# A change to a kernel

A Trainium2 kernel in raw Bass. Each change is traced through the code before it is run; then its result is given, and at the end why.

## The inputs

From the reference program:

~~~python
D_MODEL = 1024
BATCH = 1
SEQ = 512
DEPTH = 1
NSA_HEADS = 16
NSA_KV_GROUPS = 4
NSA_Q_PER_GROUP = NSA_HEADS // NSA_KV_GROUPS
NSA_HEAD_DIM = 64
CMP_BLOCK = 32
CMP_STRIDE = 16
CMP_HIDDEN = 4 * NSA_HEAD_DIM
SEL_BLOCK = 64
SEL_TOPK = 8
WINDOW = 512
Q_BLOCK = 64
SSM_D_INNER = 2 * D_MODEL
SSM_HEAD_DIM = 64
SSM_HEADS = SSM_D_INNER // SSM_HEAD_DIM
SSM_GROUPS = 4
SSM_STATE = 128
SSM_CONV = 4
SSM_CHUNK = 128
FFN_HIDDEN = 2816
FFN_CONV = 3
Q_W = NSA_HEADS * NSA_HEAD_DIM
KV_W = NSA_KV_GROUPS * NSA_HEAD_DIM
NSA_GATE_W = 3 * NSA_HEADS
SSM_BC_W = SSM_GROUPS * SSM_STATE
SSM_XBC_W = SSM_D_INNER + 2 * SSM_BC_W
IN_SIZES = (Q_W, KV_W, KV_W, KV_W, KV_W, KV_W, KV_W, NSA_GATE_W, SSM_D_INNER, SSM_XBC_W, SSM_HEADS, D_MODEL, D_MODEL)
IN_W = Q_W + 6 * KV_W + NSA_GATE_W + SSM_D_INNER + SSM_XBC_W + SSM_HEADS + 2 * D_MODEL
EPS = 1e-6
NEG_INF = -1e30
kernel_name = 'hybrid_nsa_ssd_convglu_block'
~~~

The reference program's inputs, by name, type and shape:

~~~text
x: float32 [1, 512, 1024]
norm1_w: float32 [1, 1024]
w_in: float32 [1, 1024, 9808]
nsa_q_gain: float32 [1, 64]
nsa_k_gain: float32 [1, 3, 64]
cmp_pe_k: float32 [1, 32, 64]
cmp_pe_v: float32 [1, 32, 64]
cmp_wk1: float32 [1, 2048, 256]
cmp_wk2: float32 [1, 256, 64]
cmp_wv1: float32 [1, 2048, 256]
cmp_wv2: float32 [1, 256, 64]
ssm_conv_w: float32 [1, 4, 3072]
ssm_conv_b: float32 [1, 3072]
ssm_dt_bias: float32 [1, 32]
ssm_a_log: float32 [1, 32]
ssm_d: float32 [1, 32]
ssm_norm_w: float32 [1, 2048]
w_proj_a: float32 [1, 1024, 1024]
w_proj_b: float32 [1, 2048, 1024]
w_out: float32 [1, 1024, 1024]
norm2_w: float32 [1, 1024]
ffn_w_up: float32 [1, 1024, 5632]
ffn_conv_w: float32 [1, 3, 5632]
ffn_conv_b: float32 [1, 5632]
ffn_w_down: float32 [1, 2816, 1024]
~~~

## The kernel

This version passes the check below. Parts that the changes do not touch are left out, as marked.

~~~python
from contextlib import ExitStack
import concourse.bass as bass
from concourse import mybir
F32 = mybir.dt.float32
F32R = mybir.dt.float32r
I32 = mybir.dt.int32
ALU = mybir.AluOpType
ACT = mybir.ActivationFunctionType
AX = mybir.AxisListType
ds = bass.ds
P = 128
T = 512
NT = T // P
D = 1024
KD = D // P
G = 4
R = 4
DH = 64
NH = G * R
NC = (T - 32) // 16 + 1
# ... lines 21 to 23 left out
F = 2816
FB = F // P
# ... lines 26 to 33 left out
FW2, FBI, N1, N2, SN = 0, 44, 88, 96, 104
PRE_BLOCKS = 9
GROUP_BLOCKS = 14
# ... lines 37 to 39 left out
U_MRG = B_MRG = U_GAT + GATE_BLOCKS - 4
U_OUT, B_OUT = U_MRG + 3 * KD, B_MRG + 2 * KD
U_UP, B_UP = U_OUT + KD, B_OUT + KD
# ... lines 43 to 49 stand in the diff
    def value(self):
        return self.base + self.k if self.i is None else self.i * self.per + (self.base + self.k)
    def done(self, ins):
        ins.then_inc(self.sem, 1)
        self.k += 1
    def fence(self):
        self.eng.wait_ge(self.sem, self.value())
    def loop(self, i, per):
        self.base, self.k, self.i, self.per = self.base + self.k, 0, i, per
    def end(self, trips):
        assert self.k == self.per, (self.k, self.per)
        self.base, self.k, self.i = self.base + trips * self.per, 0, None
def wait_alone(eng, sem, value, passed):
    eng.wait_ge(sem, value)
    eng.sem_inc(passed, 1)
def program(nc, io, out, spill):
    with ExitStack() as ctx:
        def sb(name, shape, dt=F32, c=ctx):
            return c.enter_context(nc.sbuf_tensor(name, shape, dt))
        def bank(name):
            return ctx.enter_context(nc.psum_tensor(name, [P, 512], F32))
        def sem(name):
            return ctx.enter_context(nc.semaphore(name))
# ... lines 73 to 76 left out
        pcol = sb("pcol", [P, 3, P])
        stat = sb("stat", [P, NT])
        rstd = sb("rstd", [P, 32])
# ... lines 80 to 84 left out
        ph1 = ExitStack()
# ... lines 86 to 99 left out
        kcT = sb("kcT", [P, G, 32], c=ph1)
# ... lines 101 to 117 left out
        sq = sb("sq", [P, NT, P], c=ph1)
        ss = sb("ss", [P, 4, 8], c=ph1)
# ... lines 120 to 126 stand in the diff
        cs = sb("cs", [P, NT, R, 32], c=ph1)
        cstat = sb("cstat", [P, 3, NT * R], c=ph1)
        WID = 1280
        off = {3: 0, 2: 512, 1: 896, 0: 1152}
        negmx = [sb(f"negmx{i}", [P, NT], c=ph1) for i in range(2)]
        rsum = [sb(f"rsum{i}", [P, NT], c=ph1) for i in range(2)]
# ... lines 133 to 139 stand in the diff
        amask = [sb(f"amask{i}", [P, 4, P], c=ph1) for i in range(2)]
        Ldec = [sb(f"Ldec{i}", [P, 4, P], c=ph1) for i in range(2)]
# ... lines 142 to 156 left out
        zs = piece_c[:, :].rearrange("p (c t) -> p c t", c=NT)
# ... lines 158 to 162 left out
        mT = hT
# ... lines 164 to 166 left out
        ph3 = ExitStack()
        h2T = [sb("h2T_hi", [P, KD, T], F32R, ph3), sb("h2T_lo", [P, KD, T], F32R, ph3)]
        x1 = sb("x1", [P, NT, D], c=ph3)
        xres = sb("xres", [P, NT, D], c=ph3)
        ochan = [sb(f"ochan{i}", [P, T], c=ph3) for i in range(2)]
        otok = [sb(f"otok{i}", [P, NT, P], c=ph3) for i in range(2)]
        otile = [sb(f"otile{i}", [P, NT, P], c=ph3) for i in range(2)]
        u_rw = sb("u_raw", [P, 2 * T], c=ph3)
# ... lines 175 to 180 stand in the diff
        tb = [bank("t0"), bank("t1")]
        s0, s1, s2, ob = bank("s0"), bank("s1"), bank("s2"), bank("ob")
        w_loaded = [sem("w_loaded0"), sem("w_loaded1")]
        w_hi, w_lo, mm_done, g_rel = sem("w_hi"), sem("w_lo"), sem("mm_done"), sem("g_rel")
        x_loaded, p_loaded, c_loaded = sem("x_loaded"), sem("p_loaded"), sem("c_loaded")
        sp_passed, dve_passed = sem("sp_passed"), sem("dve_passed")
        const_ready, prow_zero = sem("const_ready"), sem("prow_zero")
        t_fill, t_rel = sem("t_fill"), sem("t_rel")
        act_seq, dve_seq, pool_seq = sem("act_seq"), sem("dve_seq"), sem("pool_seq")
        pcol_ready, sumsq, xn_ready, h_hi, h_lo = (sem(n) for n in (
            "pcol_ready", "sumsq", "xn_ready", "h_hi", "h_lo"))
        sp_in, sp_exp, sp_u, sp_ln, ea_log, adt_ready = (sem(n) for n in (
            "sp_in", "sp_exp", "sp_u", "sp_ln", "ea_log", "adt_ready"))
        dec_ready, hid_ready, kc_ready, gates_ready = (sem(n) for n in (
            "dec_ready", "hid_ready", "kc_ready", "gates_ready"))
        tokn_ready, gcopy_ready = sem("tokn_ready"), sem("gcopy_ready")
        s_fill, s_rel, c_sub, c_exp, pc_ready = (sem(n) for n in (
# ... lines 198 to 204 stand in the diff
        xdt_ready, state_ready, yz_ready, ysq_done, yn_rstd, yn_ready = (sem(n) for n in (
            "xdt_ready", "state_ready", "yz_ready", "ysq_done", "yn_rstd", "yn_ready"))
        bar = [sem("phase1_over"), sem("phase2_over"), sem("pre_over")]
# ... lines 208 to 218 stand in the diff
        K_TOK, K_BACK, K_CMP, K_XZ, K_BT, K_ST, K_YO, K_Y = 0, 4, 12, 42, 50, 52, 55, 58
# ... lines 220 to 224 left out
        def _(sp):
            def load(u, slot, parts):
                if not isinstance(u, int) or u >= 2:
                    if isinstance(u, int):
                        sp.wait_ge(w_lo, u - 1)
# ... lines 230 to 275 left out
                load(s + (U_GAT - 4), slot, halves(slot, w_in_cols(s * P + C_GA)))
# ... lines 277 to 284 stand in the diff
            y_back(0)
# ... lines 286 to 355 left out
        def _(pe):
# ... lines 357 to 359 left out
            def transposes(tau, par, pieces):
                fill(tau)
                for dst, src in pieces:
                    n = src.shape[0]
                    last = nc.tensor.transpose(dst, src, ident[0:n, 0:n])
                last.then_inc(t_fill, 1)
            def gemm(B, par, units, movs, between=None):
                pe.wait_ge(g_rel, B - 1) if (not isinstance(B, int) or B >= 2) else None
                total = sum(n for _, _, n in units)
                k = 0
                for u, slot, n in units:
                    pe.wait_ge(w_lo, u + 1)
                    for kk in range(n):
                        if between and k in between:
                            between[k]()
                        hi, lo = movs[0][:, k, :], movs[1][:, k, :]
                        w, wl = whi[slot][:, kk, :], wlo[slot][:, kk, :]
                        nc.tensor.matmul(gb[par][:, :], w, hi, start=k == 0, stop=False)
                        nc.tensor.matmul(gb[par][:, :], w, lo, start=False, stop=False)
                        ins = nc.tensor.matmul(gb[par][:, :], wl, hi, start=False, stop=k == total - 1)
                        k += 1
                    ins.then_inc(mm_done, 1)
# ... lines 382 to 442 left out
            with pe.Fori(0, G) as g:
                def T_(k):
                    return g * TG + (TP + k), (TP + k) % 2
                def grp_gemm(b, between=None):
                    i = g * GROUP_BLOCKS + (U_GRP + b)
                    gemm(i, (B_GRP + b) % 2, [(i, (U_GRP + b) % 2, 8)], hT, between)
                for b in range(4):
                    tau, par = T_(K_TOK + b)
# ... lines 451 to 480 stand in the diff
                                                   kT[br][h:h + DH, 0:P * (i + 1)], start=True, stop=True)
                        ins.then_inc(s_fill, 1)
                scores(0)
                for n in range(8):
# ... lines 485 to 501 left out
                    between = {3: lambda: p_transposes((0, 1)), 6: lambda: p_transposes((2, 3))}
# ... lines 503 to 506 left out
                    if n == 4:
                        pe.wait_ge(y_ready, g * 6 + 1)
                    for j in range(NT):
                        pe.wait_ge(t_rel, g * TG + (TP + K_UNIT[n] + j + 1))
# ... lines 511 to 514 left out
                        ins = nc.tensor.matmul(orow, vcg[:, r, :], pcT[:, :], start=False, stop=True)
# ... lines 516 to 527 stand in the diff
                        pe.wait_ge(seg_exp, g * 8 + (k - 1))
                    for h in range(4):
                        ins = nc.tensor.matmul((s1, s2)[k % 2][:, P * h:P * (h + 1)], amask[k % 2][:, h, :],
# ... lines 531 to 585 left out
            with pe.Fori(0, KD // 2) as m2:
                for j in range(2):
                    def U(q):
                        return m2 * 6 + (U_MRG + 3 * j + q), (U_MRG + 3 * j + q) % 2, 8
                    gemm(m2 * 4 + (B_MRG + 2 * j), B_MRG % 2, [U(0)], ya)
                    gemm(m2 * 4 + (B_MRG + 2 * j + 1), (B_MRG + 1) % 2, [U(1), U(2)], yb_)
            pe.drain().then_inc(bar[1], 1)
# ... lines 593 to 619 stand in the diff
            def hi(u, slot):
                if not isinstance(u, int) or u >= 2:
                    act.wait_ge(mm_done, u - 1)
                act.wait_ge(w_loaded[slot], 16 * u + (32 if slot == 0 else 16))
                nc.scalar.activation(whi[slot][:, :, :], wraw[slot][:, :, :], ACT.Copy).then_inc(w_hi, 1)
            def t_wait(tau):
                act.wait_ge(t_fill, tau + 1)
            def split_h(rnd, src_tau, wcol, dst):
                for k in range(KD):
                    tau = src_tau + k
                    t_wait(tau)
                    if k >= 2 or rnd:
                        act.wait_ge(h_lo, rnd * KD + k - 1)
                    nc.scalar.activation(hstage[k % 2][:, :], tb[tau % 2][:, :], ACT.Copy,
                                         scale=pcol[:, 2, wcol + k:wcol + k + 1]).then_inc(t_rel, 1)
# ... lines 635 to 650 left out
            for half in range(2):
                cols = slice(DH * half, DH * (half + 1))
# ... lines 653 to 714 left out
            act.sem_inc(t_rel, 1)
            first_chan(1)
            t_wait(12)
            nc.scalar.activation(kv_c[:, :, :, :].rearrange("p q g d -> p (q g d)"), tb[0][0:NC, :], ACT.Copy).then_inc(t_rel, 1)
            first_chan(2)
            t_wait(13)
            nc.scalar.activation(dec[:, :, :, :].rearrange("p q i h -> p (q i h)"), tb[1][:, 0:384], ACT.Exp).then_inc(t_rel, 1)
            first_chan(3)
            t_wait(14)
            nc.scalar.activation(kcT[:, :, 0:NC], tb[0][:, 0:P].rearrange("p (g c) -> p g c", g=G)[:, :, 0:NC], ACT.Copy,
# ... lines 725 to 732 stand in the diff
                def took(b):
                    u = g * GROUP_BLOCKS + (U_GRP + b)
                    hi(u + 2, (U_GRP + b) % 2)
                    return gb[(B_GRP + b) % 2]
                def evac_tok(b):
                    tau, par = T_(K_TOK + b)
                    t_wait(tau)
                    nc.scalar.activation(tok[:, b, :, :].rearrange("p i n -> p (i n)"), tb[par][:, :], ACT.Copy).then_inc(t_rel, 1)
                def evac_chan(b):
                    src = took(BF + b)
                    nc.scalar.activation(chan[:, b, :], src[:, :], ACT.Copy).then_inc(g_rel, 1)
                def evac_x(b):
                    src = took(b)
                    q = b - BX
                    if q >= 2:
                        act.wait_ge(conv_done, g * 6 + (q - 1))
# ... lines 749 to 781 stand in the diff
                        for q in range(2):
                            tau, par = T_(K_CMP + q)
                            t_wait(tau)
                            nc.scalar.activation(pcT[:, 256 * q:256 * (q + 1)], tb[par][:, 0:256], ACT.Copy).then_inc(t_rel, 1)
                    for j in range(NT):
                        tau, par = T_(K_UNIT[n] + j)
                        w = P * (NT - j)
                        t_wait(tau)
# ... lines 790 to 799 stand in the diff
                    t_wait(tau)
                    nc.scalar.activation(Xt[:, c, :], tb[par][:, :], ACT.Copy).then_inc(t_rel, 1)
                    t_wait(tau + 1)
                    nc.scalar.activation(zs[:, c, :], tb[1 - par][:, :], ACT.Silu).then_inc(t_rel, 1)
                evac_chan(0)
                for q in range(2):
                    tau, par = T_(K_BT + q)
                    t_wait(tau)
                    nc.scalar.activation(Bt[:, 2 * q:2 * q + 2, :].rearrange("p c n -> p (c n)"), tb[par][:, 0:256],
                                         ACT.Copy).then_inc(t_rel, 1)
# ... lines 810 to 817 left out
                for c in range(3):
                    tau, par = T_(K_ST + c)
                    t_wait(tau)
                    dst = state[:, 0, :] if c == 0 else stc[:, c - 1, :]
                    nc.scalar.activation(dst, tb[par][:, :], ACT.Copy).then_inc(t_rel, 1)
                evac_chan(1)
                for k in range(8):
                    if k < 6:
                        seg_e(k + 2)
                    if k % 2 == 1 and k < 7:
                        tau, par = T_(K_YO + k // 2)
                        t_wait(tau)
                        nc.scalar.activation(yoff[:, k // 2, :], tb[par][:, :], ACT.Copy).then_inc(t_rel, 1)
                    if k >= 3 and k % 2 == 1:
                        c = (k - 3) // 2
                        act.wait_ge(yz_ready, g * 4 + (c + 1))
                        nc.scalar.activation(junk[:, :], zs[:, c, :], ACT.Square, accum_out=stat[:, c:c + 1]).then_inc(ysq_done, 1)
                        act.wait_ge(ysq_done, g * 4 + (c + 1))
                act.wait_ge(yz_ready, g * 4 + 4)
# ... lines 837 to 851 stand in the diff
            nc.scalar.activation(sg[:, 0:4, :], chan[:, :, :], ACT.Sigmoid).then_inc(gates_ready, 1)
            for s in range(4, GATE_BLOCKS):
                u = U_GAT - 4 + s
                hi(u + 2, u % 2)
                nc.scalar.activation(sg[:, s, :], gb[u % 2][:, :], ACT.Sigmoid).then_inc(g_rel, 1)
                if 6 <= s < 12:
                    i = s - 6
                    act.wait_ge(y_loaded[i], 16)
                    nc.scalar.activation(yT[0][:, 4 * i:4 * i + 4, :], yT[1][:, 4 * i:4 * i + 4, :].bitcast(F32),
                                         ACT.Copy).then_inc(yT_hi, 1)
            with act.Fori(0, KD // 2) as m2:
                for j in range(2):
# ... lines 864 to 868 left out
                    nc.scalar.activation(pj[:, 0, :], gb[B_MRG % 2][:, :], ACT.Copy).then_inc(g_rel, 1)
                    took(1)
                    took(2)
                    nc.scalar.activation(pj[:, 1, :], gb[(B_MRG + 1) % 2][:, :], ACT.Copy).then_inc(g_rel, 1)
                    act.wait_ge(mrg_ready, m * 2 + 4)
                    nc.scalar.activation(mT[0][:, ds(m, 1), :].rearrange("p a t -> p (a t)"), hstage[j][:, :],
# ... lines 875 to 897 stand in the diff
                    hi(j * 2 + (U_UP + q + 2), (U_UP + q) % 2)
                    act.wait_ge(u_conv, j * 2 + (q + 1))
                    nc.scalar.activation(u_raw[q][:, :], gb[(B_UP + q) % 2][:, :], ACT.Copy).then_inc(g_rel, 1)
                act.wait_ge(u_conv, j * 2 + 4)
# ... lines 902 to 926 stand in the diff
        def _(dve):
            seq = Count(dve, dve_seq)
            V = nc.vector
            def rsqrt(dst, src, n, scale, last=None):
                rows_ = src.shape[0]
                v, y, a = (newton[i][0:rows_, 0:n] for i in range(3))
                seq.done(V.tensor_scalar(v, src, scale, EPS, ALU.mult, ALU.add))
                seq.fence()
                seq.done(V.tensor_scalar(a.bitcast(I32), v.bitcast(I32), 1, None, ALU.logical_shift_right))
                seq.fence()
                seq.done(V.tensor_scalar(y.bitcast(I32), a.bitcast(I32), -1, 0x5F3759DF, ALU.mult, ALU.add))
                for it in range(3):
                    seq.fence()
                    seq.done(V.scalar_tensor_tensor(a, y, -0.5, y, ALU.mult, ALU.mult))
                    seq.fence()
                    seq.done(V.tensor_tensor(a, a, v, ALU.mult))
                    seq.fence()
                    out_ = dst if it == 2 else y
                    ins_ = V.scalar_tensor_tensor(out_, a, 1.5, y, ALU.add, ALU.mult)
                    if it == 2 and last is not None:
                        ins_.then_inc(last, 1)
                    else:
                        seq.done(ins_)
                if last is None:
                    seq.fence()
# ... lines 952 to 1010 left out
            dve.wait_ge(const_ready, CONSTS)
# ... lines 1012 to 1017 stand in the diff
                def rel(k):
                    dve.wait_ge(t_rel, g * TG + (TP + k + 1))
# ... lines 1020 to 1022 left out
                def conv(q):
                    col = g * 4 + q if q < 4 else g + (16 if q == 4 else 20)
                    w = [pcol[:, 0, ds(col + (24 * s + CW), 1)] for s in range(4)]
                    x_, y_ = xraw[q % 2], xc[:, q, :]
                    dve.wait_ge(g_rel, g * GROUP_BLOCKS + (B_GRP + BX + q + 1))
                    seq.done(V.tensor_scalar(y_, x_[:, :], w[3], pcol[:, 0, ds(col + CB_, 1)], ALU.mult, ALU.add))
                    for s in range(1, 4):
                        seq.fence()
                        ins_ = V.scalar_tensor_tensor(y_[:, s:T], x_[:, 0:T - s], w[3 - s], y_[:, s:T], ALU.mult, ALU.add)
                        if s < 3:
                            seq.done(ins_)
# ... lines 1034 to 1040 stand in the diff
                        seq.done(ins)
                ins.then_inc(gcopy_ready, 1)
                for r in range(R):
# ... lines 1044 to 1054 left out
                for b in range(4):
                    rs = rstd[:, 8 * b:8 * b + 8].rearrange("p (i a) -> p i a", i=NT)
                    src = tok[:, b, :, :].rearrange("p i (a d) -> p i a d", a=2)
                    for a in range(2):
                        h = a if b < 2 else 0
                        ins = V.tensor_tensor(tokn[:, b, :, DH * a:DH * (a + 1)], src[:, :, h, :],
                                              rs[:, :, h:h + 1].broadcast_to((P, NT, DH)), ALU.mult)
                        if a == 0:
                            seq.done(ins)
# ... lines 1064 to 1079 stand in the diff
                                ALU.subtract).then_inc(c_sub, 1)
# ... lines 1081 to 1087 stand in the diff
                                                          hbias[r % 2][:, P * (3 - i):T], -1.0, 3e38, ALU.add, ALU.min,
                                                          negmx[n % 2][:, i:i + 1])
                        ins_.then_inc(s_rel, 1)
                def comp_probs():
# ... lines 1092 to 1103 left out
                    V.tensor_tensor(cs3, cs3, cstat[:, 0, :].unsqueeze(2).broadcast_to((P, NT * R, NC)),
                                    ALU.mult).then_inc(pc_ready, 1)
                def scale(n):
# ... lines 1107 to 1112 left out
                    for i in range(NT):
                        pr = prob[n % 2][:, off[i]:off[i] + P * (i + 1)]
                        ins_ = V.tensor_scalar(pr, pr, pscale[n % 2][:, i:i + 1], None, ALU.mult)
                        if i < NT - 1:
# ... lines 1117 to 1123 stand in the diff
                        head_bias(n // 2 + 1)
                        seq.fence()
                    if n < 7:
# ... lines 1127 to 1134 stand in the diff
                    return ap.rearrange("p (e d) -> p e d", e=SE)
                def am(k):
                    c, half = k // 2, k % 2
                    if k >= 2:
                        dve.wait_ge(seg_fill, g * 8 + (k - 1))
                    V.tensor_tensor(amask[k % 2][:, :, :], gt[:, :].unsqueeze(1).broadcast_to((P, 4, P)),
                                    bc(adt[:, c, ds(g * SE + 4 * half, 4)], 4, P), ALU.mult).then_inc(am_ready, 1)
                am(0)
                am(1)
                for c in range(NT):
                    rel(K_XZ + 2 * c)
                    ins = V.tensor_tensor(heads(xdt[:, c, :]), heads(Xt[:, c, :]), bc(dt_all[:, c, ds(g * SE, SE)]), ALU.mult)
                    if c < 3:
                        seq.done(ins)
                        seq.fence()
# ... lines 1150 to 1159 stand in the diff
                    if c:
# ... lines 1161 to 1168 left out
                    V.tensor_tensor(zs[:, c, :], xdt[:, c, :], zs[:, c, :], ALU.mult).then_inc(yz_ready, 1)
                for k in range(8):
                    c = k // 2
                    dve.wait_ge(seg_exp, g * 8 + (k + 1))
                    V.tensor_tensor(Ldec[k % 2][:, :, :], Ldec[k % 2][:, :, :],
                                    CBm[:, c:c + 1, :].broadcast_to((P, 4, P)), ALU.mult).then_inc(m_ready, 1)
                    if k < 6:
                        am(k + 2)
                    if k < 3:
                        rel(K_ST + k)
                        if k == 0:
                            V.tensor_copy(rstd[:, 0:1], state[:, 0, 0:1]).then_inc(state_ready, 1)
                        else:
                            seq.done(V.tensor_tensor(heads(state[:, k, :]), heads(state[:, k - 1, :]),
                                                     bc(dec[:, 2, k, ds(g * SE, SE)]), ALU.mult))
# ... lines 1184 to 1190 stand in the diff
                        seq.fence()
                    if k >= 3 and k % 2 == 1:
                        combine((k - 3) // 2)
# ... lines 1194 to 1199 stand in the diff
            dve.sem_inc(mrg_ready, 2)
# ... lines 1201 to 1206 left out
            with dve.Fori(0, KD // 2) as m2:
                seq.loop(m2, 2)
                for j in range(2):
# ... lines 1210 to 1218 left out
                    V.tensor_tensor(hstage[j][:, :], pj[:, 0, :], pj[:, 1, :], ALU.add).then_inc(mrg_ready, 1)
                    dve.wait_ge(m_hi, m + 1)
                    V.tensor_tensor(one(mT[1], m), hstage[j][:, :], one(mT[0], m).bitcast(F32), ALU.subtract).then_inc(m_lo, 1)
# ... lines 1222 to 1224 left out
            dve.sem_inc(x1_ready, 2)
            dve.sem_inc(o_ready, 2)
# ... lines 1227 to 1244 stand in the diff
                for q in range(2):
                    w = [pcol[:, 1, ds(j + (FW01 + 44 * s + FB * q), 1)] for s in range(2)]
                    w.append(pcol[:, 2, ds(j + (FW2 + FB * q), 1)])
                    dve.wait_ge(g_rel, j * 2 + (B_UP + q + 1))
# ... lines 1249 to 1275 left out
def kernel(**inputs):
# ... lines 1277 to 1286 left out
    spill = nc.dram_tensor("spill", (24, P, T), F32, kind="Internal").ap()
# ... lines 1288 to 1290 left out
~~~

## The check

Each version is built for the chip and then run in the instruction-level simulator with its race detector on. The run must end, and the outputs must be finite and agree with the reference within bounds. A version can fail by a data race, a semaphore race, a deadlock, NaN or inf, wrong values, a read of memory that it has not written, or a refusal by the build. The simulator fills memory that was never written with NaN and refuses most reads of bytes that still belong to an earlier tile.

## Change 1, to the kernel above

~~~diff
--- before.py
+++ after.py
@@ -43,7 +43,7 @@
 U_DN, B_DN = U_UP + 2 * FB, B_UP + 2 * FB
 UNITS = U_DN + 3 * KD
 BX, BB, BC, BZ, BF = 0, 4, 5, 6, 10
-DVE_GRP = 135
+DVE_GRP = 130
 class Count:
     def __init__(self, eng, sem):
         self.eng, self.sem, self.base, self.k, self.i, self.per = eng, sem, 0, 0, None, 0
@@ -120,7 +120,7 @@
         tokn = sb("tokn", [P, 4, NT, P], c=ph1)
         qT = [sb(f"qT{i}", [P, T], c=ph1) for i in range(2)]
         kT = [sb(f"kT{i}", [P, T], c=ph1) for i in range(2)]
-        kcg = sb("kcg", [P, NC], c=ph1)
+        kcg = sb("kcg", [P, 2, NC], c=ph1)
         vcg = sb("vcg", [P, R, DH], c=ph1)
         hbias = [sb(f"hbias{i}", [P, T], c=ph1) for i in range(2)]
         cbias = sb("cbias", [P, NT, R, NC], c=ph1)
@@ -133,7 +133,7 @@
         pscale = [sb(f"pscale{i}", [P, NT], c=ph1) for i in range(2)]
         offT = [0, 512, 896, 1152]
         junk = sb("junk", [P, T], c=ph1)
-        ybuf = [sb(f"ybuf{i}", [P, T], c=ph1) for i in range(3)]
+        obuf = [sb(f"obuf{i}", [P, T], c=ph1) for i in range(2)]
         xraw = [sb(f"xraw{i}", [P, T], c=ph1) for i in range(2)]
         xc = sb("xc", [P, 6, T], c=ph1)
         zchan = sb("zchan", [P, 4, T], c=ph1)
@@ -175,6 +175,8 @@
         u_raw = [u_rw[:, T * i:T * (i + 1)] for i in range(2)]
         u_c = [sb(f"u_c{i}", [P, T], c=ph3) for i in range(2)]
         u_a = sb("u_a", [P, T], c=ph3)
+        xsq = u_a[:, :].rearrange("p (i n) -> p i n", i=NT)
+        xss = sb("xss", [P, KD, NT], c=ph3)
         aT = [sb("aT_hi", [P, FB, T], F32R, ph3), sb("aT_lo", [P, FB, T], F32R, ph3)]
         ph3.close()
         gb = [bank("g0"), bank("g1")]
@@ -198,7 +200,7 @@
             "s_fill", "s_rel", "c_sub", "c_exp", "pc_ready"))
         p_exp, p_ready, pv_done = sem("p_exp"), sem("p_ready"), sem("pv_done")
         y_ready = sem("y_ready")
-        st_done = [sem(f"st_done{i}") for i in range(3)]
+        o_stored, z_stored = [sem("o_stored0"), sem("o_stored1")], sem("z_stored")
         conv_done, xc_ready = sem("conv_done"), sem("xc_ready")
         am_ready, seg_fill, seg_exp, m_ready, ymm = (sem(n) for n in (
             "am_ready", "seg_fill", "seg_exp", "m_ready", "ymm"))
@@ -208,11 +210,13 @@
         y_loaded = [sem(f"y_loaded{i}") for i in range(6)]
         yT_hi, yT_lo, xr_loaded = sem("yT_hi_done"), sem("yT_lo_done"), sem("xr_loaded")
         mrg_ready, m_hi, m_lo = sem("mrg_ready"), sem("m_hi"), sem("m_lo")
-        x1_ready, o_ready = sem("x1_ready"), sem("o_ready")
+        x2n_ready = [sem("x2n_ready0"), sem("x2n_ready1")]
+        x1_ready, x1_rstd, o_ready = sem("x1_ready"), sem("x1_rstd"), sem("o_ready")
         out_done = [sem("out_done0"), sem("out_done1")]
         silu_u, u_conv, a_ready, a_hi, a_lo = (sem(n) for n in (
             "silu_u", "u_conv", "a_ready", "a_hi", "a_lo"))
         TP, TG = 15, 62
+        SG = 1 + 8 * 3 + 1
         T_OUT = TP + TG * G
         T_H2 = T_OUT + KD
         T_DN = T_H2 + KD
@@ -277,8 +281,9 @@
             for s in range(6):
                 gate_unit(s, s % 2)
             sp.wait_ge(bar[0], 3)
-            for i in range(3):
-                sp.wait_ge(st_done[i], 16 * (2 * G + 1))
+            for i in range(2):
+                sp.wait_ge(o_stored[i], 16 * (G + 1))
+            sp.wait_ge(z_stored, 64 * (G + 1))
             def y_back(i):
                 sp.dma_start(yT[1][:, 4 * i:4 * i + 4, :].bitcast(F32),
                              spill[4 * i:4 * i + 4].rearrange("k p t -> p k t")).then_inc(y_loaded[i], 16)
@@ -451,30 +456,29 @@
                     pe.wait_ge(g_rel, g * GROUP_BLOCKS + (B_GRP - 4 + b + 1))
                     transposes(tau, par, [(tb[par][:, P * i:P * (i + 1)], chan[:, b, P * i:P * (i + 1)])
                                           for i in range(NT)])
+                def backs(bs):
+                    for b in bs:
+                        tau, par = T_(K_BACK + b)
+                        pe.wait_ge(tokn_ready, g * 4 + (b + 1))
+                        transposes(tau, par, [(tb[par][:, P * i:P * (i + 1)], tokn[:, b, i, :]) for i in range(NT)])
                 grp_gemm(BX)
-                grp_gemm(BX + 1)
-                for b in range(4):
-                    tau, par = T_(K_BACK + b)
-                    pe.wait_ge(tokn_ready, g * 4 + (b + 1))
-                    transposes(tau, par, [(tb[par][:, P * i:P * (i + 1)], tokn[:, b, i, :]) for i in range(NT)])
+                grp_gemm(BX + 1, {4: lambda: backs((0, 1)), 6: lambda: backs((2, 3))})
                 pe.wait_ge(t_rel, g * TG + (TP + K_BACK + 4))
                 pe.wait_ge(gcopy_ready, g + 1)
-                for par, bk in enumerate((s0, s1)):
-                    for i in range(NT):
-                        for r in (par, par + 2):
-                            h = DH * par
-                            o = (i * 2 + r // 2) * NC
-                            ins = nc.tensor.matmul(bk[:, o:o + NC], qT[r // 2][h:h + DH, P * i:P * (i + 1)],
-                                                   kcg[h:h + DH, :], start=True, stop=True)
-                    ins.then_inc(s_fill, 1)
+                for i in range(NT):
+                    for pair in range(2):
+                        o = (i * 2 + pair) * 2 * NC
+                        ins = nc.tensor.matmul(s0[:, o:o + 2 * NC], qT[pair][:, P * i:P * (i + 1)],
+                                               kcg[:, :, :].rearrange("p a c -> p (a c)"), start=True, stop=True)
+                ins.then_inc(s_fill, 1)
                 def scores(n):
                     r, br = n // 2, n % 2
                     h = DH * (r % 2)
                     for q, (bk, tiles) in enumerate(((s0, (3,)), (s1, (2,)), (s2, (1, 0)))):
                         if n == 0:
-                            pe.wait_ge(s_rel, g * 27 + min(q + 1, 2))
+                            pe.wait_ge(s_rel, g * SG + 1)
                         else:
-                            pe.wait_ge(s_rel, g * 27 + (2 + 3 * (n - 1) + q + 1))
+                            pe.wait_ge(s_rel, g * SG + (1 + 3 * (n - 1) + q + 1))
                         for i in tiles:
                             o = 256 if i == 0 else 0
                             ins = nc.tensor.matmul(bk[:, o:o + P * (i + 1)], qT[r // 2][h:h + DH, P * i:P * (i + 1)],
@@ -516,12 +520,13 @@
                     ins.then_inc(pv_done, 1)
                 def xz_transposes(c):
                     pe.wait_ge(xc_ready, g + 1)
+                    pe.wait_ge(g_rel, g * GROUP_BLOCKS + (B_GRP + BZ + 4))
                     for q, src in enumerate((xc, zchan)):
                         tau, par = T_(K_XZ + 2 * c + q)
                         transposes(tau, par, [(tb[par][:, P * b:P * (b + 1)], src[:, b, P * c:P * (c + 1)])
                                               for b in range(4)])
-                grp_gemm(BF, {5: lambda: xz_transposes(0), 6: lambda: xz_transposes(1), 7: lambda: xz_transposes(2)})
-                xz_transposes(3)
+                grp_gemm(BF, {3: lambda: xz_transposes(0), 4: lambda: xz_transposes(1),
+                              6: lambda: xz_transposes(2), 7: lambda: xz_transposes(3)})
                 def seg(k):
                     pe.wait_ge(am_ready, g * 8 + (k + 1))
                     if k >= 2:
@@ -593,27 +598,34 @@
             def back(src, tau, par, need):
                 pe.wait_ge(g_rel, need)
                 transposes(tau, par, [(tb[par][:, P * i:P * (i + 1)], src[:, P * i:P * (i + 1)]) for i in range(NT)])
-            pe.wait_ge(m_lo, KD)
-            with pe.Fori(0, KD // 2) as m2:
-                for j in range(2):
-                    gemm(m2 * 2 + (B_OUT + j), (B_OUT + j) % 2, [(m2 * 2 + (U_OUT + j), (U_OUT + j) % 2, 8)], mT)
-                for j in range(2):
-                    back(ochan[j], m2 * 2 + (T_OUT + j), (T_OUT + j) % 2, m2 * 2 + (B_OUT + j + 1))
-            pe.wait_ge(xn_ready, 2)
+            def project(m, j, u0, b0, t0, ntiles, mov, between=None):
+                n = len(ntiles)
+                between = dict(between or {})
+                if not isinstance(m, int) or m:
+                    between[3] = lambda: back(ochan[1 - j], m + (t0 - 1), (t0 + j - 1) % 2, m + b0)
+                gemm(m + b0, (b0 + j) % 2, [(m * n + (u0 + q), (u0 + n * j + q) % 2, ntiles[q]) for q in range(n)],
+                     mov, between)
+            def projections(u0, b0, t0, ntiles, mov, between):
+                project(0, 0, u0, b0, t0, ntiles, mov, between)
+                with pe.Fori(0, KD // 2 - 1) as m2:
+                    project(m2 * 2 + 1, 1, u0, b0, t0, ntiles, mov)
+                    project(m2 * 2 + 2, 0, u0, b0, t0, ntiles, mov)
+                project(KD - 1, 1, u0, b0, t0, ntiles, mov)
+                back(ochan[1], t0 + KD - 1, (t0 + KD - 1) % 2, b0 + KD)
+            pe.wait_ge(m_lo, KD - 2)
+            projections(U_OUT, B_OUT, T_OUT, (8,), mT, {6: lambda: pe.wait_ge(m_lo, KD - 1), 7: lambda: pe.wait_ge(m_lo, KD)})
             for k in range(KD):
                 tau = T_H2 + k
+                if k in (0, KD // 2):
+                    pe.wait_ge(x2n_ready[2 * k // KD], NT)
                 transposes(tau, tau % 2, [(tb[tau % 2][:, P * i:P * (i + 1)], xres[:, i, P * k:P * (k + 1)])
                                           for i in range(NT)])
             pe.wait_ge(h_lo, 2 * KD)
             with pe.Fori(0, FB) as j:
                 for q in range(2):
                     gemm(j * 2 + (B_UP + q), (B_UP + q) % 2, [(j * 2 + (U_UP + q), (U_UP + q) % 2, 8)], h2T)
-            pe.wait_ge(a_lo, FB)
-            with pe.Fori(0, KD // 2) as m2:
-                for j in range(2):
-                    gemm(m2 * 2 + (B_DN + j), (B_DN + j) % 2,
-                         [(m2 * 6 + (U_DN + 3 * j + q), (U_DN + 3 * j + q) % 2, (8, 8, FB - 16)[q]) for q in range(3)], aT)
-                    back(ochan[j], m2 * 2 + (T_DN + j), (T_DN + j) % 2, m2 * 2 + (B_DN + j + 1))
+            pe.wait_ge(a_lo, FB - 2)
+            projections(U_DN, B_DN, T_DN, (8, 8, FB - 16), aT, {FB - 2: lambda: pe.wait_ge(a_lo, FB)})
         @block.scalar
         def _(act):
             seq = Count(act, act_seq)
@@ -725,8 +737,9 @@
                                  scale=pcol[:, 0, KG:KG + 1]).then_inc(t_rel, 1)
             act.drain().then_inc(bar[2], 1)
             act.wait_ge(bar[2], 3)
-            for i in range(3):
-                act.sem_inc(st_done[i], 16)
+            act.sem_inc(o_stored[0], 16)
+            act.sem_inc(o_stored[1], 16)
+            act.sem_inc(z_stored, 64)
             with act.Fori(0, G) as g:
                 def T_(k):
                     return g * TG + (TP + k), (TP + k) % 2
@@ -749,33 +762,40 @@
                     nc.scalar.activation(xraw[q % 2][:, :], src[:, :], ACT.Copy).then_inc(g_rel, 1)
                 def evac_z(b):
                     src = took(b)
+                    if b == BZ:
+                        act.wait_ge(z_stored, g * 64 + 64)
                     nc.scalar.activation(zchan[:, b - BZ, :], src[:, :], ACT.Copy).then_inc(g_rel, 1)
                 for b in range(4):
                     evac_tok(b)
                 evac_x(BX)
-                evac_x(BX + 1)
                 for b, (dst, gain) in enumerate(((qT[0], QG), (qT[1], QG), (kT[0], KG + 1), (kT[1], KG + 2))):
                     tau, par = T_(K_BACK + b)
                     t_wait(tau)
                     nc.scalar.activation(dst[:, :], tb[par][:, :], ACT.Copy, scale=pcol[:, 0, gain:gain + 1]).then_inc(t_rel, 1)
+                evac_x(BX + 1)
                 act.wait_ge(c_sub, g + 1)
                 cs3 = cs[:, :, :, :].rearrange("p i r c -> p (i r) c")[:, :, 0:NC]
                 nc.scalar.activation(cs3, cs3, ACT.Exp).then_inc(c_exp, 1)
-                def spill_out(e, kt, make):
-                    act.wait_ge(st_done[e % 3], g * 32 + 16 * (e // 3 + 1))
-                    make(ybuf[e % 3][:, :]).then_inc(y_ready, 1)
+                def spill_out(e, kt, dst, make, stored):
+                    make(dst).then_inc(y_ready, 1)
                     act.wait_ge(y_ready, g * 6 + (e + 1))
-                    act.dma_start(spill[ds(kt, 1)].rearrange("a p t -> p (a t)"), ybuf[e % 3][:, :]).then_inc(st_done[e % 3], 16)
+                    if e >= 2:
+                        act.sem_inc(t_rel, 1)
+                    act.dma_start(spill[ds(kt, 1)].rearrange("a p t -> p (a t)"), dst).then_inc(stored, 16)
                 def o_out(pair):
                     act.wait_ge(pv_done, g * 8 + (4 * pair + 4))
-                    spill_out(pair, g * 2 + pair, lambda dst: nc.scalar.activation(dst, ob[:, :], ACT.Copy))
-                for n in range(8):
+                    act.wait_ge(o_stored[pair], g * 16 + 16)
+                    spill_out(pair, g * 2 + pair, obuf[pair][:, :],
+                              lambda dst: nc.scalar.activation(dst, ob[:, :], ACT.Copy), o_stored[pair])
+                def exps(n):
                     for i in (3, 2, 1, 0):
-                        act.wait_ge(s_rel, g * 27 + (2 + 3 * n + {3: 0, 2: 1, 1: 2, 0: 2}[i] + 1))
+                        act.wait_ge(s_rel, g * SG + (1 + 3 * n + {3: 0, 2: 1, 1: 2, 0: 2}[i] + 1))
                         o, w = off[i], P * (i + 1)
                         nc.scalar.activation(prob[n % 2][:, o:o + w], sneg[n % 2][:, o:o + w], ACT.Exp, scale=-1.0,
                                              bias=negmx[n % 2][:, i:i + 1],
                                              accum_out=rsum[n % 2][:, i:i + 1]).then_inc(p_exp, 1)
+                exps(0)
+                for n in range(8):
                     if n == 4:
                         o_out(0)
                     if n == 1:
@@ -790,10 +810,13 @@
                         if n > 0 and j == 0:
                             act.wait_ge(pv_done, g * 8 + n)
                         nc.scalar.activation(pT[:, offT[j]:offT[j] + w], tb[par][:, 0:w], ACT.Copy).then_inc(t_rel, 1)
+                    if n < 7:
+                        exps(n + 1)
                     b = BX + 2 + n
                     (evac_x if b < BZ else evac_z)(b)
-                act.wait_ge(conv_done, g * 6 + 6)
-                nc.scalar.activation(xc[:, :, :], xc[:, :, :], ACT.Silu).then_inc(xc_ready, 1)
+                    if n == 6:
+                        act.wait_ge(conv_done, g * 6 + 6)
+                        nc.scalar.activation(xc[:, :, :], xc[:, :, :], ACT.Silu).then_inc(xc_ready, 1)
                 o_out(1)
                 for c in range(NT):
                     tau, par = T_(K_XZ + 2 * c)
@@ -837,15 +860,14 @@
                 nc.scalar.activation(junk[:, :], zs[:, 3, :], ACT.Square, accum_out=stat[:, 3:4]).then_inc(ysq_done, 1)
                 evac_chan(2)
                 act.wait_ge(yn_rstd, g + 1)
-                for c in range(NT):
+                for c in range(2):
                     nc.scalar.activation(zs[:, c, :], zs[:, c, :], ACT.Copy, scale=rstd[:, c:c + 1]).then_inc(yn_ready, 1)
                 evac_chan(3)
                 for b in range(4):
                     tau, par = T_(K_Y + b)
                     t_wait(tau)
-                    spill_out(2 + b, g * 4 + (8 + b), lambda dst: nc.scalar.activation(
-                        dst, tb[par][:, :], ACT.Copy, scale=pcol[:, 2, ds(g * 4 + (SN + b), 1)]))
-                    act.sem_inc(t_rel, 1)
+                    spill_out(2 + b, g * 4 + (8 + b), zchan[:, b, :], lambda dst: nc.scalar.activation(
+                        dst, tb[par][:, :], ACT.Copy, scale=pcol[:, 2, ds(g * 4 + (SN + b), 1)]), z_stored)
             act.drain().then_inc(bar[0], 1)
             act.wait_ge(bar[0], 3)
             act.wait_ge(g_rel, B_GAT)
@@ -875,23 +897,30 @@
                                          ACT.Copy).then_inc(m_hi, 1)
             act.drain().then_inc(bar[1], 1)
             act.wait_ge(bar[1], 3)
-            with act.Fori(0, KD // 2) as m2:
-                for j in range(2):
-                    hi(m2 * 2 + (U_OUT + j + 2), (U_OUT + j) % 2)
-                    nc.scalar.activation(ochan[j][:, :], gb[(B_OUT + j) % 2][:, :], ACT.Copy).then_inc(g_rel, 1)
-                for j in range(2):
-                    tau, par = m2 * 2 + (T_OUT + j), (T_OUT + j) % 2
-                    t_wait(tau)
-                    act.wait_ge(x1_ready, m2 * 2 + (j + 1))
-                    nc.scalar.activation(otok[j][:, :, :].rearrange("p i n -> p (i n)"), tb[par][:, :], ACT.Copy).then_inc(t_rel, 1)
-            act.wait_ge(x1_ready, KD + 2)
-            for i in range(NT):
-                if i:
-                    seq.fence()
-                ins = nc.scalar.activation(u_rw[:, :], x1[:, i, :], ACT.Square, accum_out=stat[:, i:i + 1])
-                if i < NT - 1:
-                    seq.done(ins)
-            ins.then_inc(sumsq, 1)
+            def o_tokens(m, j, t0, freed):
+                t_wait(m + t0)
+                act.wait_ge(freed, m + 1)
+                nc.scalar.activation(otok[j][:, :, :].rearrange("p i n -> p (i n)"), tb[(t0 + j) % 2][:, :],
+                                     ACT.Copy).then_inc(t_rel, 1)
+            def o_chan(m, j, b0):
+                nc.scalar.activation(ochan[j][:, :], gb[(b0 + j) % 2][:, :], ACT.Copy).then_inc(g_rel, 1)
+            def out_block(m, j):
+                if not isinstance(m, int) or m:
+                    o_tokens(m - 1, 1 - j, T_OUT, x1_ready)
+                act.wait_ge(mm_done, m + (U_OUT + 1))
+                o_chan(m, j, B_OUT)
+                hi(m + (U_OUT + 2), (U_OUT + j) % 2)
+            out_block(0, 0)
+            with act.Fori(0, KD // 2 - 1) as m2:
+                out_block(m2 * 2 + 1, 1)
+                out_block(m2 * 2 + 2, 0)
+            out_block(KD - 1, 1)
+            o_tokens(KD - 1, 1, T_OUT, x1_ready)
+            act.wait_ge(x1_rstd, 1)
+            for h in range(2):
+                for i in (2, 3):
+                    cols = slice(D // 2 * h, D // 2 * (h + 1))
+                    nc.scalar.activation(xres[:, i, cols], x1[:, i, cols], ACT.Copy, scale=rstd[:, i:i + 1]).then_inc(x2n_ready[h], 1)
             split_h(1, T_H2, N2, h2T)
             with act.Fori(0, FB) as j:
                 for q in range(2):
@@ -902,25 +931,27 @@
                 nc.scalar.activation(u_c[0][:, :], u_c[0][:, :], ACT.Silu).then_inc(silu_u, 1)
                 act.wait_ge(a_ready, j + 1)
                 nc.scalar.activation(aT[0][:, ds(j, 1), :].rearrange("p a t -> p (a t)"), u_a[:, :], ACT.Copy).then_inc(a_hi, 1)
-            def down(m2, final):
-                for j in range(2):
-                    for q in range(3):
-                        if not (final and 3 * j + q >= 4):
-                            hi(m2 * 6 + (U_DN + 3 * j + q + 2), (U_DN + 3 * j + q) % 2)
-                    act.wait_ge(mm_done, m2 * 6 + (U_DN + 3 * j + 3))
-                    nc.scalar.activation(ochan[j][:, :], gb[(B_DN + j) % 2][:, :], ACT.Copy).then_inc(g_rel, 1)
-                    tau, par = m2 * 2 + (T_DN + j), (T_DN + j) % 2
-                    t_wait(tau)
-                    act.wait_ge(o_ready, m2 * 2 + (j + 1))
-                    nc.scalar.activation(otok[j][:, :, :].rearrange("p i n -> p (i n)"), tb[par][:, :], ACT.Copy).then_inc(t_rel, 1)
-                    act.wait_ge(o_ready, m2 * 2 + (j + 3))
-                    m = m2 * 2 + j
-                    dst = out[0].rearrange("(i p) d -> p i d", p=P)
-                    dst = dst[:, :, m * P:(m + 1) * P] if isinstance(m, int) else dst[:, :, ds(m * P, P)]
-                    act.dma_start(dst, otile[j][:, :, :]).then_inc(out_done[j], 16)
+            def down(m, j, last):
+                if not isinstance(m, int) or m:
+                    store(m - 1, 1 - j)
+                for q in range(3):
+                    act.wait_ge(mm_done, m * 3 + (U_DN + q + 1))
+                    if q == 2:
+                        o_chan(m, j, B_DN)
+                    if not last or q == 0:
+                        hi(m * 3 + (U_DN + q + 2), (U_DN + 3 * j + q) % 2)
+            def store(m, j):
+                o_tokens(m, j, T_DN, o_ready)
+                act.wait_ge(o_ready, m + 3)
+                dst = out[0].rearrange("(i p) d -> p i d", p=P)
+                dst = dst[:, :, m * P:(m + 1) * P] if isinstance(m, int) else dst[:, :, ds(m * P, P)]
+                act.dma_start(dst, otile[j][:, :, :]).then_inc(out_done[j], 16)
+            down(0, 0, False)
             with act.Fori(0, KD // 2 - 1) as m2:
-                down(m2, False)
-            down(KD // 2 - 1, True)
+                down(m2 * 2 + 1, 1, False)
+                down(m2 * 2 + 2, 0, False)
+            down(KD - 1, 1, True)
+            store(KD - 1, 1)
             for j in range(2):
                 act.wait_ge(out_done[j], 16 * (KD // 2 + 1))
         @block.vector
@@ -1012,6 +1043,7 @@
             dve.wait_ge(c_loaded, 80)
             seq.done(V.memset(cs[:, :, :, :], 0.0))
             seq.done(V.memset(vcg[:, :, :], 0.0))
+            seq.done(V.memset(kcg[:, :, :], 0.0))
             seq.fence()
             with dve.Fori(0, G) as g:
                 seq.loop(g, DVE_GRP)
@@ -1034,7 +1066,9 @@
                     ins_.then_inc(conv_done, 1)
                 gcols = gates[:, :, ds(g * 12, 12)].rearrange("p i (r b) -> p i r b", b=3)
                 cs3 = cs[:, :, :, :].rearrange("p i r c -> p (i r) c")[:, :, 0:NC]
-                seq.done(V.tensor_copy(kcg[:, :], kcT[:, ds(g, 1), 0:NC].rearrange("p a c -> p (a c)")))
+                for a in range(2):
+                    half = slice(DH * a, DH * (a + 1))
+                    seq.done(V.tensor_copy(kcg[half, a, :], kcT[half, ds(g, 1), 0:NC].rearrange("p a c -> p (a c)")))
                 for r in range(R):
                     ins = V.tensor_copy(vcg[32 * r:32 * r + NC, r, :], vc_all[:, ds(g, 1), :].rearrange("p a c -> p (a c)"))
                     if r < R - 1:
@@ -1064,16 +1098,10 @@
                     ins.then_inc(tokn_ready, 1)
                 conv(0)
                 seq.fence()
-                for par, bk in enumerate((s0, s1)):
-                    dve.wait_ge(s_fill, g * 27 + (par + 1))
-                    for i in range(NT):
-                        ins = V.tensor_tensor(cs[:, i, par:R:2, 0:NC], bk[:, 2 * NC * i:2 * NC * (i + 1)].rearrange(
-                            "p (r c) -> p r c", r=2), cbias[:, i, par:R:2, :], ALU.add)
-                        if i < NT - 1:
-                            seq.done(ins)
-                    ins.then_inc(s_rel, 1)
-                seq.fence()
-                dve.wait_ge(s_rel, g * 27 + 2)
+                dve.wait_ge(s_fill, g * SG + 1)
+                V.tensor_tensor(cs3, s0[:, 0:NT * R * NC].rearrange("p (n c) -> p n c", c=NC),
+                                cbias[:, :, :, :].rearrange("p i r c -> p (i r) c"), ALU.add).then_inc(s_rel, 1)
+                dve.wait_ge(s_rel, g * SG + 1)
                 seq.done(V.tensor_reduce(cstat[:, 0, :], cs3, AX.X, ALU.max))
                 seq.fence()
                 V.tensor_tensor(cs3, cs3, cstat[:, 0, :].unsqueeze(2).broadcast_to((P, NT * R, NC)),
@@ -1081,7 +1109,7 @@
                 def ttr(n):
                     r = n // 2
                     for q, (bk, tiles) in enumerate(((s0, (3,)), (s1, (2,)), (s2, (1, 0)))):
-                        wait_alone(dve, s_fill, g * 27 + (2 + 3 * n + q + 1), dve_passed)
+                        wait_alone(dve, s_fill, g * SG + (1 + 3 * n + q + 1), dve_passed)
                         for i in tiles:
                             o, w = 256 if i == 0 else 0, P * (i + 1)
                             ins_ = V.tensor_tensor_reduce(sneg[n % 2][:, off[i]:off[i] + w], bk[:, o:o + w],
@@ -1117,7 +1145,6 @@
                             seq.done(ins_)
                     ins_.then_inc(p_ready, 1)
                 ttr(0)
-                conv(1)
                 for n in range(8):
                     scale(n)
                     if n % 2 == 1 and n < 7:
@@ -1127,8 +1154,8 @@
                         ttr(n + 1)
                     if n == 0:
                         comp_probs()
-                    if BX + 2 + n < BZ:
-                        conv(2 + n)
+                    if n < 5:
+                        conv(1 + n)
                 def bc(ap, n=SE, w=DH):
                     return ap.unsqueeze(2).broadcast_to((P, n, w))
                 def heads(ap):
@@ -1150,10 +1177,10 @@
                         ins = V.tensor_tensor(heads(xdt2[:, c, :]), heads(xdt[:, c, :]),
                                               bc(dec[:, 1, c, ds(g * SE, SE)]), ALU.mult)
                     ins.then_inc(xdt_ready, 1)
-                dve.wait_ge(s_fill, g * 27 + 27)
+                dve.wait_ge(s_fill, g * SG + SG)
                 V.tensor_tensor(CBm[:, :, :], s0[:, :].rearrange("p (c n) -> p c n", c=NT),
                                 tri_le[:, :].unsqueeze(1).broadcast_to((P, NT, P)), ALU.mult).then_inc(s_rel, 1)
-                dve.wait_ge(s_rel, g * 27 + 27)
+                dve.wait_ge(s_rel, g * SG + SG)
                 def combine(c):
                     dve.wait_ge(ymm, g * 8 + (2 * c + 2))
                     yb = (ob, s0)[c % 2]
@@ -1184,7 +1211,7 @@
                             seq.fence()
                             V.tensor_tensor(state[:, k, :], state[:, k, :], stc[:, k - 1, :], ALU.add).then_inc(state_ready, 1)
                             dve.wait_ge(state_ready, g * 3 + (k + 1))
-                    if k == 2:
+                    if k == 1:
                         for cc in range(NT):
                             seq.done(V.tensor_tensor(heads(Xt[:, cc, :]), heads(Xt[:, cc, :]),
                                                      bc(drow[:, 2, ds(g * SE, SE)]), ALU.mult))
@@ -1194,6 +1221,9 @@
                 combine(3)
                 dve.wait_ge(ysq_done, g * 4 + 4)
                 rsqrt(rstd[:, 0:NT], stat[:, :], NT, 1.0 / 512, last=yn_rstd)
+                dve.wait_ge(yn_rstd, g + 1)
+                for c in (2, 3):
+                    V.tensor_scalar(zs[:, c, :], zs[:, c, :], rstd[:, c:c + 1], None, ALU.mult).then_inc(yn_ready, 1)
             seq.end(G)
             dve.drain().then_inc(bar[0], 1)
             dve.wait_ge(bar[0], 3)
@@ -1227,18 +1257,26 @@
             dve.sem_inc(u_conv, 2)
             dve.wait_ge(xr_loaded, 64)
             with dve.Fori(0, KD // 2) as m2:
+                seq.loop(m2, 4)
                 for j in range(2):
                     dve.wait_ge(t_rel, m2 * 2 + (T_OUT + j + 1))
                     cols = ds((m2 * 2 + j) * P, P)
                     V.tensor_tensor(x1[:, :, cols], otok[j][:, :, :], xres[:, :, cols], ALU.add).then_inc(x1_ready, 1)
-            dve.wait_ge(sumsq, 2)
-            dve.wait_ge(x1_ready, KD + 2)
-            rsqrt(rstd[:, 0:NT], stat[:, :], NT, 1.0 / D)
-            for i in range(NT):
-                ins = V.tensor_scalar(xres[:, i, :], x1[:, i, :], rstd[:, i:i + 1], None, ALU.mult)
-                if i < NT - 1:
-                    seq.done(ins)
-            ins.then_inc(xn_ready, 1)
+                    dve.wait_ge(x1_ready, m2 * 2 + (j + 3))
+                    seq.done(V.tensor_tensor(xsq[:, :, :], x1[:, :, cols], x1[:, :, cols], ALU.mult))
+                    seq.fence()
+                    seq.done(V.tensor_reduce(xss[:, ds(m2 * 2 + j, 1), :].rearrange("p a i -> p (a i)"), xsq[:, :, :],
+                                             AX.X, ALU.add))
+                    seq.fence()
+            seq.end(KD // 2)
+            seq.done(V.tensor_reduce(stat[:, :], xss[:, :, :].rearrange("p m i -> p i m"), AX.X, ALU.add))
+            seq.fence()
+            rsqrt(rstd[:, 0:NT], stat[:, :], NT, 1.0 / D, last=x1_rstd)
+            dve.wait_ge(x1_rstd, 1)
+            for h in range(2):
+                for i in (0, 1):
+                    cols = slice(D // 2 * h, D // 2 * (h + 1))
+                    V.tensor_scalar(xres[:, i, cols], x1[:, i, cols], rstd[:, i:i + 1], None, ALU.mult).then_inc(x2n_ready[h], 1)
             lo_h(1, h2T)
             with dve.Fori(0, FB) as j:
                 seq.loop(j, 4)
~~~

### Trace

1. Hunks in order.
- `DVE_GRP` goes from 135 to 130.
- `kcg` becomes `[P,2,NC]`. `ybuf` x3 becomes `obuf` x2. `xsq` views `u_a`, and `xss` is new.
- `st_done` is replaced by `o_stored[2]` and `z_stored`. `x2n_ready` and `x1_rstd` are new, and `SG` = 26 replaces 27.
- SP waits for the new store totals.
- PE: `backs` runs inside gemm BX+1, compressed scores go to s0 only, `xz_transposes` moves to k = 3, 4, 6, 7, and `project`/`projections` pipeline the out and down blocks.
- ACT: new store seeds, `evac_x(BX+1)` later, `exps(n+1)` earlier, Silu at n=6, two `zs` chunks instead of four, `out_block`, `down`, `store`.
- DVE: `kcg` memset and halves, one compressed add, conv shifted by one, the Xt scaling at k==1, two `zs` chunks, sums of squares per block, half of `xres`.

2. Does the DVE count agree? The `kcg` copy gives one more `seq.done`. The removed two-bank add had three per bank, so six fewer. 135+1-6 = 130. The Xt scaling keeps its four, and the `zs` ops use `yn_ready`. `seq.end` therefore asserts equal. The phase 3 loop has two `done` per j and two j, matching `seq.loop(m2, 4)`.

3. Are the s0 counts consistent? Fills: 1 compressed + 24 + 1 for CBm = 26. Releases follow the same pattern. `scores(0)` waits g*26+1. `scores(n)` waits 1+3(n-1)+q+1, so n=1, q=0 needs 2, which is the first ttr(0) release. `ttr(7)`, q=2 needs 1+21+3 = 25, and CBm needs 26. The lines of the CB matmul are left out.

4. Compressed scores. `kcg[half, a, :]` is block diagonal once `V.memset(kcg...)` has zeroed the rest, with a fence before the loop. With K=128, output column a*31+c is head 2*pair+a. The offset (i*2+pair)*62 equals (i*4+r)*31 for a=0. The last column is 495, inside one 512-column bank. The DVE view `(n c)` with n = i*4+r matches `cbias` `(i r)`. The old code read `kcg[h:h+DH]` for both h, so `kcT` holds both halves. The two copies precede the `gcopy_ready` op on DVE, whose queue the Trainium skill (PSUM page) calls strict FIFO. Reuse in group g+1 follows DVE's own wait on `s_fill` in group g. PE's write to s0 follows `gcopy_ready`, which DVE issues after the earlier group's last `combine`.

5. Can `backs` inside gemm BX+1 lock? `backs((2,3))` at k=6 needs back 0 and 1 evacuated. ACT reaches those after `evac_x(BX)`, which needs only gemm BX, and `evac_x(BX+1)` now follows the four evacuations. Had it stayed in front, ACT would wait for the gemm that waits for ACT; the move removes that. `tokn_ready` comes before `conv(0)` on DVE. No cycle.

6. Unit loop, n=0: ACT runs exps(0), evacuates pT, runs exps(1), then `evac_x(2)`. DVE runs scale(0), ttr(1), comp_probs, conv(1). `evac_x(2)` needs conv_done 1, which is conv(0). At n=3, `evac_x(5)` needs conv(3), run by DVE at n=2. conv(5) runs at n=4 and needs block 5, evacuated at n=3. At n=6 ACT waits for conv_done 6, already issued by DVE at n=4. exps(n+1) writes `prob[(n+1)%2]`, last read by the transposes of n-1, whose fills ACT has waited for. `o_out(0)` at n=4 needs PV 0..3, all behind ACT's earlier releases.

7. With Silu before the last z block, is `zchan[3]` safe for `xz_transposes`? The added `pe.wait_ge(g_rel, ... BZ + 4)` requires block 9, evacuated at n=7. ACT then does `o_out(1)` and the XZ evacuations before `evac_chan(0)`, so xz(1), (2) and (3) find released banks while gemm BF is open. Those transposes use tb, not gb.

8. Stores. Is `zchan` overwritten while a store reads it? `evac_z` at BZ waits z_stored g*64+64: seed 64 plus four stores of 16 per group. Only full totals are waited for; the DMA page on the 16 increments warns that a lower count can be filled by another DMA in flight on the same semaphore. The K_Y write to `zchan` follows ACT's own waits on the XZ fills. `obuf[pair]` has one store in flight, waited at g*16+16. The `sem_inc(t_rel)` stands after the y_ready wait for e>=2, once per tile as before.

9. At the end of phase 1 the `zchan` stores may still be reading after `act.drain`. SP waits z_stored 64*5 before reloading, and `yT` is written only after that. Whether `sg`, written by ACT soon after the barrier, covers `zchan` depends on the tile layout in lines left out. This stays a modest risk, with no printed line against it.

10. `zs` chunks on DVE: DVE waits ysq_done g*4+4, so both the squares and, through yz_ready on ACT, its own products are complete, then yn_rstd. `yn_ready` has two writers; a wait for four is unambiguous. PE's wait is in lines left out. Each K_Y transpose spans all chunks.

11. Out projection. m=0: waits m_lo 6, then 7 at k=6 and 8 at k=7, matching `mT[k]`. m=1: back(0) at k=3 waits g_rel B_OUT+1, given by ACT's `o_chan(0)`. ACT then runs o_tokens(0) (fill inside gemm 1), mm_done, `o_chan(1)`, hi. The weight for m=2 comes from hi in `out_block(0)`. m=7: back(7) follows after the loop with g_rel B_OUT+8. `ochan[j]` is rewritten for m after the fill of m-2. `freed` m+1 with seed 2 means block m-2 was consumed. Parities: (t0+j-1)%2 for tau m-1, and 3j+q for units, both right.

12. Down: m=0 waits a_lo 20, then 22 at k=20. ACT: the UP loop's last hi is U_DN+1. `down(m)` issues 3m+2, 3m+3 and 3m+4; `down(7)` only 23. The store of m-1 needs gemm m at k=3, whose unit 3m was given at down(m-1), q=1. No cycle. `out_done` totals are unchanged: seed and four each.

13. Norm: DVE waits x1_ready m+3 (seed 2) before squaring, fences before each reduce, and all eight `xss` rows are written before the final reduce. `rsqrt(..., last=x1_rstd)` is followed by its wait on both engines. `xres` is overwritten only after all adds. PE waits x2n_ready[h] for 4, two from each engine, and k<4 reads columns of h=0.

14. Is `xsq` over `u_a`, now written while PE reads `mT` = `hT`, a hazard? `u_a` stands after `h2T`, `x1` and `xres` in the ph3 stack; the place of `hT` is in lines left out. `xss` adds 128 bytes per partition, and ph1 shrinks by nearly 2 KiB. The ph3 total together with what lies below it cannot be formed from the printed lines.

15. Operands: the copies into halves start at partitions 0 and 64 on both sides; the compressed add takes one PSUM input; ACT's scale is a `[P,1]` pointer. All are legal.

16. No printed line gives a fault. The riskiest new access is `zchan` used as the store buffer, closed by `act.wait_ge(z_stored, g * 64 + 64)` and SP's 64*(G+1). What remains is overlap of tiles in lines left out. The forecast is a pass.

Verdict before the run: it passes the check (chance of passing: 80 in 100).

### Result

The version passed the check.

## Why change 1 passed

A near version failed with a data race:

~~~text
RaceCondition: Single-core race (core 0)
READ(zchan) without proper synchronization with prior op WRITE(zchan) which is Activation instruction #181, but this READ is only synchronized with Activation instructions through #179.
Prior Instruction I-3995 : ACT Activation out=[dt.float32@zchan_set+1536:[[2048, 128], [1, 512]]] in=[dt.float32@g0_set:[[512, 128], [1, 512]], 0, 1, 0] func=ActivationFunctionType.Copy  update:S[g_rel]++1
[cut]
~~~

From that version to this one:

~~~diff
--- before.py
+++ after.py
@@ -521,4 +521,5 @@
                 def xz_transposes(c):
                     pe.wait_ge(xc_ready, g + 1)
+                    pe.wait_ge(g_rel, g * GROUP_BLOCKS + (B_GRP + BZ + 4))
                     for q, src in enumerate((xc, zchan)):
                         tau, par = T_(K_XZ + 2 * c + q)
~~~

The easiest place to break was `zchan`. The change moves the `xc` Silu, which increments `xc_ready`, into the unit loop at `n == 6`. The last z block is `b = BX + 2 + 7 = 9`, evacuated at n = 7, so `xc_ready` no longer implies that `zchan[:, 3, :]` is written. In the kernel before the change the Silu stood after the whole loop, and its increment covered all four z blocks.

Nothing else on PE covers block 9. Gemm BF waits `g_rel` for B - 1, that is B_GRP + 9, one short of block 9's release. The `t_rel` waits before PV(7) end at the last `pT` copy. The weight split in `took` and the z copy come after it, which likely explains why the message says "only synchronized with Activation instructions through #179" while the write is #181.

The message names `zchan_set+1536`, and 1536 = 3 * 512, the fourth z block, updating `g_rel`. The near version differs only by `pe.wait_ge(g_rel, g * GROUP_BLOCKS + (B_GRP + BZ + 4))`; BZ + 4 = 10 is block 9's release. The rule comes from the message: a read must be synchronized with the prior write. The wait cannot lock: block 9's evacuation needs gemm 9, not BF.

On a chip. No chip run of this version is shown, and a pass in the simulator leaves that open.

The trace in hindsight. Step 7 decided it: it asked whether `zchan[3]` is safe once Silu precedes the last z block, and closed it with the `g_rel` line that the near version lacks. Step 16 ranked the store reuse of `zchan` above it as the riskiest access; no run shown takes its waits away. The pass settles, for the simulator only, the doubts resting on left-out lines: the layout of `sg` and `zchan` after phase 1 (step 9), the place of `hT` against `u_a` and the ph3 space (step 14), PE's `yn_ready` wait and the extent of the K_Y transposes (step 10), and the CB matmul (step 3).

To carry over. When an increment that other waits rely on is moved earlier on its engine, list the writes it used to follow and check that each reader of those writes has its own wait, with the count worked out for the last block.
